# A change to a kernel

A Trainium2 kernel in raw Bass. Each change is traced through the code before it is run; then its result is given, and at the end why.

## The inputs

From the reference program:

~~~python
D_MODEL = 1024
BATCH = 1
SEQ = 256
DEPTH = 2
CHUNK = 64
QBLOCK = 128
HG_HEADS = 4
HG_DK = 128
HG_DV = 128
HG_WIDTH = HG_HEADS * HG_DK
SA_HEADS = 8
SA_DH = 64
SA_WIDTH = SA_HEADS * SA_DH
SA_LATENT = 128
IDX_HEADS = 4
IDX_DIM = 64
TOPK_MAX = 256
SB_HEADS = 8
SB_DH = 64
SB_WIDTH = SB_HEADS * SB_DH
N_BRANCH = 3
BRANCH_WIDTH = 512
D_FF = 2816
N_EXPERTS = 8
TOP_K_EXPERTS = 2
D_FF_EXPERT = 2816
N_DENSE = (DEPTH + 1) // 2
N_MOE = DEPTH // 2
PLE_DIM = 256
EPS = 1e-6
IN_SPLITS = (HG_WIDTH, HG_WIDTH, HG_HEADS * HG_DV, HG_HEADS * HG_DV,
             SA_WIDTH, SA_LATENT, IDX_HEADS * IDX_DIM, IDX_DIM, IDX_HEADS,
             SB_WIDTH, SB_WIDTH, SB_WIDTH, N_BRANCH * D_MODEL)
IN_WIDTH = sum(IN_SPLITS)
kernel_name = "hybrid_hgrn2_dsa_stickbreak_moe_block"
F32 = jnp.float32
_drawn_inputs = setup_inputs
def setup_inputs(seed: int = 0) -> dict:
    key = jax.random.key(seed)
    ks = jax.random.split(key, 24)
    D = D_MODEL
    def nrm(k, shape, fan_in):
        return jax.random.normal(k, shape, F32) * (fan_in ** -0.5)
    def gain(k, shape):
        return 1.0 + 0.02 * jax.random.normal(k, shape, F32)
    return {
        "x": jax.random.normal(ks[0], (BATCH, SEQ, D), F32),
        "p": jax.random.normal(ks[1], (DEPTH, BATCH, SEQ, PLE_DIM), F32),
        "lb_param": 0.1 * jax.random.normal(ks[2], (DEPTH, HG_WIDTH), F32),
        "norm_mix": gain(ks[3], (DEPTH, D)),
        "w_in": nrm(ks[4], (DEPTH, D, IN_WIDTH), D),
        "hg_onorm": gain(ks[5], (DEPTH, HG_DV)),
        "sa_cnorm": gain(ks[6], (DEPTH, SA_LATENT)),
        "sa_wk": nrm(ks[7], (DEPTH, SA_LATENT, SA_DH), SA_LATENT),
        "sa_wv": nrm(ks[8], (DEPTH, SA_LATENT, SA_DH), SA_LATENT),
        "w_branch": nrm(ks[9], (DEPTH, N_BRANCH, BRANCH_WIDTH, D), BRANCH_WIDTH),
        "w_out": nrm(ks[10], (DEPTH, D, D), D),
        "norm_ffn": gain(ks[11], (DEPTH, D)),
        "dense_wg": nrm(ks[12], (N_DENSE, D, D_FF), D),
        "dense_wu": nrm(ks[13], (N_DENSE, D, D_FF), D),
        "dense_wd": nrm(ks[14], (N_DENSE, D_FF, D), D_FF),
        "moe_router": nrm(ks[15], (N_MOE, D, N_EXPERTS), D),
        "moe_wg": nrm(ks[16], (N_MOE, N_EXPERTS, D, D_FF_EXPERT), D),
        "moe_wu": nrm(ks[17], (N_MOE, N_EXPERTS, D, D_FF_EXPERT), D),
        "moe_wd": nrm(ks[18], (N_MOE, N_EXPERTS, D_FF_EXPERT, D), D_FF_EXPERT),
        "norm_ple": gain(ks[19], (DEPTH, D)),
        "ple_gate": nrm(ks[20], (DEPTH, D, D), D),
        "ple_proj": nrm(ks[21], (DEPTH, PLE_DIM, D), PLE_DIM),
        "norm_final": gain(ks[22], (D,)),
    }
def setup_inputs(seed=0):
    import zlib
    import numpy as np
    out = dict(_drawn_inputs(seed))
    spreads = {}
    factors = {'lb_param': 5.36,
     'hg_onorm': 3.237,
     'sa_cnorm': 3.633,
     'norm_ple': 6.096,
     'norm_final': 2.832}
    for name, (base, spread) in spreads.items():
        noise = np.random.default_rng([zlib.crc32(name.encode()), seed]).standard_normal(out[name].shape)
        drawn = base * np.exp(spread * noise) if base else spread * noise
        out[name] = __import__('jax').numpy.asarray(drawn.astype(out[name].dtype))
    for name, factor in factors.items():
        out[name] = (out[name] * factor).astype(out[name].dtype)
    return out
~~~

## The kernel

This version passes the check below. Parts that the changes do not touch are left out, as marked.

~~~python
import concourse.bass as bass
from concourse import mybir
from contextlib import ExitStack
P = 128
SEQ, D = 256, 1024
DEPTH = 2
NT = SEQ // P
KC = D // P
WIDTH = 512
HG_H, SA_H, SB_H, DH, IDX_H = 4, 8, 8, 64, 4
TOPK = 64
FF = 2816
FS = 256
NS = FF // FS
NE = 8
Q = 32
NB = (3, 2, 3, 2, 3, 2, 3, 2)
CAPS = [Q * n for n in NB]
# ... lines 19 to 46 left out
MOE_ORDER += [("gate", 1, 0), ("gate", 1, 1), ("gate", 1, 2), ("down", 0, 0), ("gate", 1, 3), ("down", 1, 0), ("up", 1, 0),
              ("up", 1, 1), ("down", 2, 0), ("up", 1, 2), ("up", 1, 3), ("down", 3, 0)]
MOE_ORDER += [("gate", 2, 0), ("gate", 2, 1), ("gate", 2, 2), ("down", 4, 0), ("gate", 2, 3), ("down", 5, 0), ("up", 2, 0),
              ("up", 2, 1), ("up", 2, 2), ("up", 2, 3)]
MOE_ORDER += [("down", j, 0) for j in range(6, NS)]
# ... lines 52 to 63 left out
for last in range(M0 - WR, M0):
# ... lines 65 to 87 left out
def build(nc, x, p, lb_param, norm_mix, w_in, hg_onorm, sa_cnorm, sa_wk, sa_wv, w_branch, w_out,
# ... lines 89 to 94 left out
    with ctx:
        def sb(name, cols, dt=f32):
            return ctx.enter_context(nc.sbuf_tensor(name, [P, cols], dt))
        def sem(name):
            return ctx.enter_context(nc.semaphore(name))
# ... lines 100 to 115 left out
        ident, later, ones = sb("ident", P), sb("later", P), sb("ones", P)
# ... lines 117 to 125 left out
        psel = ahi[:, 4608:4864]
        biggest, spare, order = sb("biggest", 1, i32), sb("spare", 1), sb("expert_order", NE, u32)
        ps = ctx.enter_context(nc.psum_tensor("ps", [P, 8 * 512], f32))
        def bank(b, n=512, off=0):
            return ps[:, b * 512 + off:b * 512 + off + n]
# ... lines 131 to 149 left out
        T = ZHG + 4096
        def wk(off, n):
            return arena[:, off:off + n]
# ... lines 153 to 162 left out
        def u_nat(t):
            return wk(ZHG + 1024 + t * D, D)
        def onorm(layer):
            return gains[:, 6 * KC + layer:6 * KC + layer + 1]
        def gain(r, c):
            o = 2 * KC * (r % 3) + KC * (r // 3) + c
            return gains[:, o:o + 1]
# ... lines 170 to 187 left out
        hi_ready, lo_ready, gemm_done = sem("hi_ready"), sem("lo_ready"), sem("gemm_done")
        acc_out_act, acc_out_dve = sem("acc_out_act"), sem("acc_out_dve")
        squares, rstd_ready, u_ready = sem("squares"), sem("rstd_ready"), sem("u_ready")
        at_ready, at_hi, at_lo = sem("aT_ready"), sem("aT_hi"), sem("aT_lo")
        out_tile0, h_tile0 = sem("out_tile0"), sem("h_tile0_ready")
        h_half, merged_ready, down_half = sem("h_half_ready"), sem("merged_ready"), sem("down_half_done")
        ple_gate_ready, h_last, vt_psum = sem("ple_gate_ready"), sem("h_last_parts"), sem("vT_psum")
        router_landed = sem("router_landed")
        pe_step, act_step, dve_step = sem("pe_step"), sem("act_step"), sem("dve_step")
        even_heads = sem("even_heads")
        sb_sig, sb_masked = sem("sb_sig"), sem("sb_masked")
        c_squares, c_rstd, c_ready = sem("c_squares"), sem("c_rstd"), sem("c_ready")
        sa_relu, sa_neg_max, sa_exp = sem("sa_relu"), sem("sa_neg_max"), sem("sa_exp")
        hg_sig, hg_gsig, hg_gs, hg_x = sem("hg_sig"), sem("hg_gsig"), sem("hg_gs"), sem("hg_x")
        hg_ss, hg_rstd = sem("hg_ss"), sem("hg_rstd")
# ... lines 203 to 208 stand in the diff
        sel_ready, pos_done, pos_ready, total_done = (sem("sel_ready"), sem("pos_done"), sem("pos_ready"),
                                                      sem("total_done"))
        proj_done, proj_kept = sem("proj_done"), sem("proj_kept")
        last_combined, out_scaled = sem("last_combined"), [sem("out_scaled0"), sem("out_scaled1")]
        gate_tile0 = sem("gate_tile0")
        onehot, turned_out = sem("onehot"), sem("turned_places_out")
        gathered, x_act, x_dve = sem("gathered"), sem("x_out_act"), sem("x_out_dve")
        m_silu, m_ff, m_tr, m_fft = sem("moe_silu"), sem("moe_ff"), sem("moe_ffT_psum"), sem("moe_ffT")
        m_y, m_y_moved, order_ready = sem("moe_y"), sem("moe_y_moved"), sem("order_ready")
        spread, turned, combined, added = (sem("spread_places"), sem("places_turned"), sem("expert_combined"),
                                           sem("expert_added"))
        stored = sem("stored")
        o_landed, o_used, o_onehot, o_gathered, o_ct = (sem("over_landed"), sem("over_used"), sem("over_onehot"),
                                                        sem("over_gathered"), sem("over_combT"))
        o_tokens, o_up, o_silu, o_ff, o_tr = (sem("over_tokens"), sem("over_up"), sem("over_silu"), sem("over_ff"),
# ... lines 224 to 252 left out
        for j in range(1, NS):
            ORDER += [("up", j, 0), ("up", j, 1), ("down", j - 1, 0)]
        ORDER += [("down", NS - 1, 0)]
        def moe_granule(e, k):
# ... lines 257 to 261 left out
            if kind == "down":
# ... lines 263 to 266 left out
        def ff_granule(k, part, wg, wu, down):
            kind, j, q = ORDER[k]
            if kind == "down":
                return wide(down(j))
# ... lines 271 to 293 left out
        def upto(steps, layer, i):
            return layer * len(steps) + sum(s <= i for s in steps)
# ... lines 296 to 314 left out
        def up_bank(j):
            return 6 if j == 1 else 2
        def turned_bank(j):
            return 4 if j == 0 else 6 + j % 2
        LOGITS, COMB, SEL, POS = T, T + 32, T + 64, T + 96
        TOP, GAP = T + 128, T + 160
        SEL_RSTD = GAP + 52
        VO, FFTO = T + 3072, T + 4096
        SIL, FFN_, CPN, CSB, Y = T + 256, T + 512, T + 768, T + 1024, T + 1536
        SPREAD, YM = T + 256, T + 6656
        VT = T + 5120
        XG = T + 5120
        PT, PT_LO = (4096, 4096), (4096, 1536)
        sil, ff = ff_area[:, 0:768], ff_area[:, 768:1536]
        def row(e):
# ... lines 330 to 335 stand in the diff
            return slice(Q * i, Q * i + Q)
        def ffT(d, n=768, first=0):
            return ffT_area[:, 768 * (d % 2) + first:768 * (d % 2) + first + n]
        def rounds(e):
            return NB[e] - 1
        def round_no(e, d, n):
            return sum(PAIRS * rounds(f) for f in range(e)) + d * rounds(e) + n
        def sorting(first, n):
            return ffT_area[:, 1536 + first:1536 + first + n]
        def by_rank(first, e, t):
            return sorting(first + NE * t + RANK[e], 1)
        LAST_BANKS = (0, 1, 4, 5)
        PROJ_BANKS = (1, 3, 5, 7)
        def proj_sums(half, t=None):
            a = raw(PROJ_SLOT)[:, half * 1024:half * 1024 + 1024]
# ... lines 351 to 388 left out
        def _(sp):
# ... lines 390 to 462 left out
            for t in range(NT):
                sp.wait_ge(out_scaled[t], t + 1)
                sp.dma_start(out[0, t * P:(t + 1) * P, :], u_nat(t)).then_inc(stored, 16)
            sp.wait_ge(stored, 16 * NT)
        @block.gpsimd
        def _(pool):
# ... lines 469 to 473 left out
            link(pool.memset(ident[:, :], 0.0))
# ... lines 475 to 477 left out
            pool.affine_select(out=ident[:, :], in_=ident[:, :], compare_op=ALU.not_equal, fill=1.0,
# ... lines 479 to 483 left out
            def build_masks():
# ... lines 485 to 487 left out
                link(pool.tensor_copy(mf[:, 0:P], ident[:, :]))
# ... lines 489 to 538 left out
        def _(act):
            def copy(dst, src):
                return nc.scalar.activation(dst, src, ACT.Copy)
            def split_hi(ring, src, w):
                for o, v in zip(halves(whi, ring, w), halves(src, 0, w)):
                    copy(o, v).then_inc(hi_ready, 1)
# ... lines 545 to 568 left out
            def hi_of_transposes(kind, half, r=None):
                for b in range(2):
# ... lines 571 to 573 left out
                    if r is None:
                        copy(ahi[:, o:o + 512], src).then_inc(at_hi, 2)
                        continue
                    for i in range(2):
                        last = nc.scalar.activation(ahi[:, o + i * SEQ:o + (i + 1) * SEQ], src[:, i * SEQ:(i + 1) * SEQ], ACT.Copy,
                                                    scale=gain(r, 4 * half + 2 * b + i))
                    last.then_inc(at_hi, 2)
            def gate_of(layer, half):
                act.wait_ge(gemm_done, G_PLE0 + 2 * half + 3 if layer == 0 else M0 + N_MOE + 2 * half + 2)
                for t in range(NT):
                    nc.scalar.activation(wk(T + half * 1024 + t * 512, 512), bank(GATE[half] + t), ACT.Sigmoid,
                                         scale=rstd(3 * layer + 2, t)).then_inc(ple_gate_ready, 1)
            def sb_sigmoids(part, first):
                keep, beta = wk(K0 if part != 1 else K1, 1024), wk(BETA + 1024 * part, 1024)
                nc.scalar.activation(keep, bank(first, 1024), ACT.Sigmoid, scale=-SCALE).then_inc(sb_sig, 1)
                nc.scalar.activation(beta, bank(first, 1024), ACT.Sigmoid, scale=SCALE).then_inc(sb_sig, 1)
            def exps(layer, part):
                heads, n, off, col = SA_PARTS[part]
                act.wait_ge(sa_neg_max, 3 * layer + part + 1)
                for i in range(heads):
                    v = wk(PB + off + i * n, n)
                    last = nc.scalar.activation(v, v, ACT.Exp, bias=nmx[:, col + i:col + i + 1], scale=SCALE,
                                                accum_out=sums[:, col + i:col + i + 1])
                last.then_inc(sa_exp, 1)
            def mixer(layer, i):
                if i <= 21 and i != 13 or i >= 31:
                    act.wait_ge(pe_step, layer * N_STEPS + i + 1)
                if i == 0:
                    act.wait_ge(pool_consts, 5)
                    copy(wk(QT, 1024), bank(4, 1024)).then_inc(act_step, 1)
# ... lines 604 to 607 left out
                elif i in (4, 6, 8):
# ... lines 609 to 611 left out
                    copy(wk(dst, 1024), bank(first, 1024)).then_inc(act_step, 1)
                elif i == 5:
                    copy(wk(IQT, 512), bank(4))
                    copy(wk(IKT, 256), bank(5, 256)).then_inc(act_step, 1)
# ... lines 616 to 625 left out
                elif i == 10:
                    copy(ahi[:, 2048:3072], bank(4, 1024)).then_inc(act_step, 1)
                elif i == 11:
                    copy(wk(SQT, 1024), bank(6, 1024)).then_inc(act_step, 1)
                elif i == 12:
                    copy(wk(KT2, 512), bank(6)).then_inc(act_step, 1)
                elif i == 14:
                    exps(layer, 0)
                elif i in (16, 17, 18):
                    copy(wk((PT0, PT1[0], PT1[1])[i - 16], 1024), bank((4, 6, 4)[i - 16], 1024)).then_inc(act_step, 1)
                    if i == 16:
                        exps(layer, 2)
                elif i in (19, 20):
                    copy(sa_out(ahi, i - 19), sa_sum(i - 19)).then_inc(act_step, 1)
                elif i == 21:
                    nc.scalar.activation(wk(HF, 1024), bank(4, 1024), ACT.Sigmoid).then_inc(hg_sig, 1)
                    nc.scalar.activation(wk(HK, 1024), bank(4, 1024), ACT.Sigmoid, scale=-1.0).then_inc(hg_sig, 1)
                    copy(wk(HQ, 1024), bank(6, 1024)).then_inc(act_step, 1)
# ... lines 644 to 647 left out
                elif i == 32:
                    nc.scalar.activation(ahi[:, 4096:5120], bank(4, 1024), ACT.Copy, scale=onorm(layer)).then_inc(act_step, 1)
            def ffT_out(e, d, n):
                act.wait_ge(m_tr, round_no(e, d, n + 1))
                w = 384 if NB[e] == 3 or d == PAIRS - 1 else 512
                copy(ffT(d, w, 384 * n), bank(6, w)).then_inc(m_fft, 1)
# ... lines 654 to 657 left out
            for layer in range(DEPTH):
                base = layer * L1
                if layer == 0:
                    act.wait_ge(pool_consts, 2)
                    copy(lbt[:, 12:13], ident[:, 0:1])
# ... lines 663 to 671 left out
                for g in range(G_OUT):
                    if g in SLICE_DONE:
# ... lines 674 to 678 left out
                        if s == 5:
                            for t in range(NT):
                                last = nc.scalar.activation(zs(s, t), bank(b + t), ACT.Silu, scale=rstd(3 * layer, t))
                            last.then_inc(acc_out_act, 1)
                        elif s < 9:
                            nc.scalar.activation(zs(s, 0, SLICES[s][1]), bank(b, SLICES[s][1]), ACT.Copy,
                                                 scale=rstd(3 * layer, 0)).then_inc(acc_out_act, 1)
                        else:
# ... lines 687 to 691 left out
                            for t in range(NT):
                                last = nc.scalar.activation(zs(s, 0, 1024)[:, t * 512:(t + 1) * 512], bank(b + t), ACT.Sigmoid,
                                                            scale=rstd(3 * layer, t))
# ... lines 695 to 716 left out
                def hi_of_p():
                    act.wait_ge(pt_ready, layer + 1)
                    copy(ahi[:, PT[layer]:PT[layer] + 512], bank(6 + layer)).then_inc(pt_hi, 1)
                def vt_out(c, first=0, n=SEQ):
                    nc.scalar.activation(wk(VT + c * SEQ + first, n), bank(4 + c // 2, n, (c % 2) * SEQ + first), ACT.Copy,
                                         scale=gain(4, c)).then_inc(vt_act, 1)
# ... lines 723 to 747 left out
                if layer == 0:
                    for k, (kind, j, q) in enumerate(ORDER):
                        if kind == "up" and q == 1:
                            act.wait_ge(gemm_done, base + G_FF + k + 1)
                            if j == 0:
                                act.wait_ge(rstd_ready, 2)
                            if j == 3:
                                load_layer_consts(1)
                            for t in range(NT):
                                nc.scalar.activation(wk(DSIL + t * FS, FS), bank(up_bank(j) + t, FS), ACT.Silu,
                                                     scale=rstd(1, t)).then_inc(d_silu, 1)
                        i = turned_with(kind, j, q)
                        if i is not None:
                            act.wait_ge(d_tr, i + 1)
                            o = 2048 + 512 * (i % 2)
                            copy(ahi[:, o:o + 512], bank(turned_bank(i))).then_inc(d_thi, 1)
# ... lines 764 to 771 stand in the diff
                        last = nc.scalar.activation(wk(GAP + 10 + 2 * i, 2), wk(GAP, 2), ACT.Sigmoid, scale=sign)
                    last.then_inc(gap_exp, 1)
                    act.wait_ge(gathered, 1)
                    x_out(0, 6)
                    nc.scalar.activation(spare[:, :], ident[:, 0:1], ACT.Silu)
                    act.wait_ge(rstd_ready, 5)
                    for t in range(NT):
                        nc.scalar.activation(u_nat(t), h[:, t * D:(t + 1) * D], ACT.Copy, scale=rstd(4, t)).then_inc(v_nat, 1)
                    for e in range(NE):
                        q = e % 2
                        for k, (kind, j, part) in enumerate(MOE_ORDER):
                            n = M0 + e * PER_E + k
                            if kind == "gate" and part < rounds(e) and j > 0:
                                ffT_out(e, j - 1, part)
                            if kind == "gate" and part == 3:
                                act.wait_ge(gemm_done, n + 1)
                                nc.scalar.activation(sil[:, 0:row(e)], bank(0, row(e)), ACT.Silu).then_inc(m_silu, 1)
                            if kind == "down" and j in (7, 8)[0:rounds(e)]:
                                ffT_out(e, PAIRS - 1, j - 7)
                            if k == PER_E - 1:
# ... lines 792 to 794 left out
                                if NB[e] == 3:
                                    copy(wk(YM, 768)[0:96], bank(2, 768)[0:96]).then_inc(m_y, 1)
                                else:
                                    copy(wk(YM, 512), bank(2)).then_inc(m_y, 1)
                            if e == NE - 1 and K_PROJ <= k < K_PROJ + AHEAD:
                                convert(M0 + N_MOE + k - K_PROJ)
                            if e == NE - 1 and k == K_PROJ + 2:
                                act.wait_ge(gemm_done, M0 + LAST_IN_PROJ_SLOT + 1)
                                for i in range(2 * NT):
                                    act.wait_ge(proj_done, i // NT + 1)
                                    copy(proj_sums(i // NT, i % NT), bank(PROJ_BANKS[i])).then_inc(proj_kept, 1)
                                act.wait_ge(gemm_done, M0 + LAST_IN_ROWS_SLOT + 1)
                                load_gain_row(norm_final)
                            if kind == "down" and j == 4:
                                act.wait_ge(turned, e + 1)
                                rows = slice(0, 96 if NB[e] == 3 else P)
                                copy(turned_area[rows, :], bank(7, NT * P)[rows]).then_inc(turned_out, 1)
                            if kind == "down" and j == 5 and e == NE - 1:
# ... lines 813 to 818 stand in the diff
                            act.wait_ge(o_up, u + 1)
                            nc.scalar.activation(wk(SIL, FS), bank(0, FS), ACT.Silu).then_inc(o_silu, 1)
                        act.wait_ge(o_added, 2 * NE * NT)
                first = base + G_PLE0 if layer == 0 else M0 + N_MOE
                r = 3 * layer + 2
                if layer == 1:
                    convert(first + 1)
                hi_of_transposes("ple", 0, r)
                hi_of_transposes("ple", 1, r)
                if layer == 1:
                    convert(first + 2)
                norm_squares(h_half, h_ready(layer, "ffn", 1))
                convert(first + WR)
                convert(first + 1 + WR)
                act.wait_ge(rstd_ready, r + 1)
# ... lines 834 to 840 left out
                else:
                    for half in range(2):
                        for t in range(NT):
                            if half == 1:
                                act.wait_ge(*((gate_tile0, 1) if t == 0 else (gemm_done, first + 4)))
                                nc.scalar.activation(wk(T + 1024 + t * 512, 512), bank(GATE[1] + t), ACT.Sigmoid,
                                                     scale=rstd(3 * layer + 2, t)).then_inc(ple_gate_ready, 1)
# ... lines 848 to 853 left out
            nc.scalar.activation(u_nat(1)[:, 512:D], u_nat(1)[:, 512:D], ACT.Copy, scale=rstd(3 * DEPTH, 1)).then_inc(out_scaled[1], 1)
        @block.vector
        def _(dve):
# ... lines 857 to 874 left out
            def lo_of_transposes(kind, half, r=None):
                for b in range(2):
# ... lines 877 to 882 left out
                    for i in range(2):
                        a = slice(o + i * SEQ, o + (i + 1) * SEQ)
                        last = V.scalar_tensor_tensor(out=alo[:, a], in0=src[:, i * SEQ:(i + 1) * SEQ],
                                                      scalar=gain(r, 4 * half + 2 * b + i), in1=ahi[:, a].bitcast(f32),
# ... lines 887 to 1078 left out
            for layer in range(DEPTH):
# ... lines 1080 to 1148 left out
                if layer == 0:
# ... lines 1150 to 1153 left out
                    for k, (kind, j, q) in enumerate(ORDER):
# ... lines 1155 to 1162 left out
                        if kind == "down" and j == NS - 1:
# ... lines 1164 to 1171 left out
                else:
# ... lines 1173 to 1179 left out
                    def vt_out(t):
                        dve.wait_ge(vt_psum, 3 + t)
                        for c in range(6, 8):
                            V.tensor_scalar(wk(VT + c * SEQ + t * P, P), bank(4 + c // 2, P, (c % 2) * SEQ + t * P), gain(4, c), None,
# ... lines 1184 to 1213 left out
                    def place_by_rank(e):
                        for t in range(NT):
                            V.tensor_scalar(psel[:, t * P:(t + 1) * P], slots_iota[:, :], by_rank(POS_R, e, t),
                                            by_rank(SEL_R, e, t), ALU.is_equal, ALU.mult).then_inc(onehot, 1)
                    def place_tokens(e, done, weighted=False):
                        for t in range(NT):
                            V.tensor_scalar(psel[:, t * P:(t + 1) * P], slots_iota[:, :], col(POS + 16 * t, e),
# ... lines 1221 to 1228 left out
                    def sort_experts():
# ... lines 1230 to 1238 left out
                        for e in range(NE):
                            last = V.memset(sorting(CAP_R + RANK[e], 1), float(CAPS[e]))
# ... lines 1241 to 1256 left out
                    def spread_places(e):
                        for t in range(NT):
                            n, times = (96, 1) if NB[e] == 3 else (64, 2)
# ... lines 1260 to 1263 left out
                    def move_fourth(e, n):
# ... lines 1265 to 1267 left out
                        for b in range(3):
                            last = V.tensor_copy(wk(YM + 768, 256)[tile_rows(b)], bank(2, 256, 256 * b)[tile_rows(3)])
# ... lines 1270 to 1274 left out
                    def add_last_expert():
# ... lines 1276 to 1281 left out
                        with overflow(dve):
# ... lines 1283 to 1288 left out
                            with dve.Fori(0, 2) as lap:
# ... lines 1290 to 1298 left out
                                                    bank(6, 1024).rearrange("p (c s) -> p c s", c=KC),
                                                    gains[:, 3 * KC:4 * KC].unsqueeze(2).broadcast_to([P, KC, P]), ALU.mult)\
                                        .then_inc(o_tokens, 1)
                                    with dve.Fori(0, NS) as j:
                                        dve.wait_ge(o_silu, e * NS + j + 1)
                                        V.tensor_tensor(wk(FFN_, FS), wk(SIL, FS), bank(0, FS, FS), ALU.mult).then_inc(o_ff, 1)
                                        dve.wait_ge(o_tr, e * NS + j + 1)
                                        V.tensor_copy(wk(FFTO, 256), bank(4, 256)).then_inc(o_fft, 1)
                                        dve.wait_ge(o_used, e * (3 * NS + 1) + j * 3 + 4)
                                        V.tensor_tensor(wk(Y, 1024), wk(Y, 1024), bank(2, 1024), ALU.add).then_inc(o_y, 1)
                                        dve.wait_ge(o_y, e * NS + j + 1)
                                    for t in range(NT):
                                        dve.wait_ge(o_combined, e * 2 + t + 1)
                                        add_to_h(h[:, t * D:(t + 1) * D], bank(6, 1024)).then_inc(o_added, 1)
                                    dve.wait_ge(o_added, e * 2 + 2)
# ... lines 1314 to 1321 stand in the diff
                    dve.wait_ge(total_done, 1)
                    sort_experts()
                    for e in range(NE):
                        q = e % 2
                        for k, (kind, j, part) in enumerate(MOE_ORDER):
                            n = M0 + e * PER_E + k
                            if e > 0 and k in (2, 5):
                                add_expert(e - 1, k // 3)
                            if kind == "up" and part == 3:
                                dve.wait_ge(m_silu, e * PAIRS + j + 1)
                                dve.wait_ge(gemm_done, n + 1)
                                V.tensor_tensor(ff[:, 0:row(e)], sil[:, 0:row(e)], bank(4, row(e)), ALU.mult).then_inc(m_ff, 1)
                            if e == NE - 1 and K_PROJ <= k < K_PROJ + AHEAD:
                                convert(M0 + N_MOE + k - K_PROJ)
                            if e == NE - 1 and k == PER_E - 1:
                                add_last_expert()
                            if kind == "down" and j == 1 and e + 1 < NE:
                                dve.wait_ge(gathered, 2 * (e + 1))
                                place_by_rank(e + 1)
                            if kind == "down" and j == 2 and e == 0:
                                dve.wait_ge(gap_exp, 1)
                                for i, o in enumerate((one, two)):
                                    w = by_tile(GAP + 10 + 2 * i, 1, 1).broadcast_to([P, NT, NE])
                                    last = V.tensor_tensor(o, o, w, ALU.mult)
                                link(last)
                                link(V.tensor_tensor(by_tile(COMB, 8, 16), one, two, ALU.add))
                                for i, o in enumerate((ranked(ONE_R), ranked(TWO_R))):
                                    w = by_tile(GAP + 10 + 2 * i, 1, 1).broadcast_to([P, NT, NE])
                                    last = V.tensor_tensor(o, o, w, ALU.mult)
                                link(last)
                                link(V.tensor_tensor(sorting(COMB_R, 2 * NE), sorting(ONE_R, 2 * NE), sorting(TWO_R, 2 * NE), ALU.add))
                            if kind == "down" and j == 3:
                                if e > 0:
                                    dve.wait_ge(turned, e)
                                spread_places(e)
                            if kind == "down" and j == 5 and e == NE - 1:
                                lo_of_p()
                            if kind == "down" and j == 7 and e + 1 < NE:
                                dve.wait_ge(gathered, 2 * e + 4)
                                x_out(e + 1)
                            if k == PER_E - 1 and NB[e] == 3:
                                move_fourth(e, n)
                first = base + G_PLE0 if layer == 0 else M0 + N_MOE
                r = 3 * layer + 2
                lo_of_transposes("ple", 0, r)
                if layer == 1:
                    convert(first + 1)
                lo_of_transposes("ple", 1, r)
                if layer == 1:
                    convert(first + 2)
                convert(first + WR)
                convert(first + 1 + WR)
                def gated(half, t=None):
                    n, o = (1024, half * 1024) if t is None else (512, half * 1024 + t * 512)
                    if layer == 0:
                        dve.wait_ge(gemm_done, first + 1)
# ... lines 1378 to 1393 left out
                else:
                    convert(first + 2 + WR)
                    dve.wait_ge(gain_row_landed, 16)
                    for half in range(2):
                        for t in range(NT):
# ... lines 1399 to 1401 left out
                            V.scalar_tensor_tensor(out=u_nat(t)[:, o], in0=h[:, t * D + half * 512:t * D + half * 512 + 512],
# ... lines 1403 to 1406 left out
            V.tensor_scalar(u_nat(0), u_nat(0), rstd(3 * DEPTH, 0), None, ALU.mult).then_inc(out_scaled[0], 1)
            dve.wait_ge(rstd_ready, 3 * DEPTH + 2)
            V.tensor_scalar(u_nat(1)[:, 0:512], u_nat(1)[:, 0:512], rstd(3 * DEPTH, 1), None, ALU.mult).then_inc(out_scaled[1], 1)
        @block.tensor
        def _(pe):
# ... lines 1412 to 1460 left out
            def transpose_half(kind, half, src):
                for b in range(2):
                    for c in range(2):
                        for t in range(NT):
                            last = TE.transpose(bank(T_BANKS[kind][half] + b, P, c * SEQ + t * P), src(4 * half + 2 * b + c, t),
                                                ident[:, :])
# ... lines 1467 to 1497 left out
            def transpose_blocks(src, n, first):
                for k in range(n):
                    last = TE.transpose(bank(first, P, k * P), wk(src + k * P, P), ident[:, :])
                return last
            def mixer(layer, i):
                if i == 0:
                    pe.wait_ge(acc_out_act, upto(ACT_OUT, layer, 1))
                    pe.wait_ge(acc_out_dve, upto(DVE_OUT, layer, 1))
                    for s in range(2):
                        for c in range(4):
                            for t in range(NT):
                                last = TE.transpose(bank(4 + 2 * s, P, c * SEQ + t * P),
                                                    zs(s, t)[:, c * P:(c + 1) * P], ident[:, :])
# ... lines 1511 to 1525 left out
                elif i == 5:
# ... lines 1527 to 1529 left out
                    for t in range(NT):
                        for c in range(2):
                            TE.transpose(bank(4, P, c * SEQ + t * P), zs(2, t)[:, P * (c + 1):P * (c + 2)], ident[:, :])
                        for r in range(2):
                            last = TE.matmul(bank(5, P, t * P)[head_rows(r)], zs(2, t)[:, 384:448], ident[:, :],
# ... lines 1535 to 1558 left out
                elif i == 11:
# ... lines 1560 to 1564 left out
                    for t in range(NT):
                        for c in range(4):
                            TE.transpose(bank(6, P, c * SEQ + t * P), zs(4, t)[:, c * P:(c + 1) * P], ident[:, :])
                        last = TE.transpose(bank(4, P, t * P), zs(2, t)[:, 0:P], ident[:, :])
# ... lines 1569 to 1604 left out
                elif i == 21:
# ... lines 1606 to 1609 left out
                    for s, first in ((6, 4), (5, 6)):
                        for c in range(HG_H):
                            for t in range(NT):
                                last = TE.transpose(bank(first, P, c * SEQ + t * P),
                                                    zs(s, t)[:, c * P:(c + 1) * P], ident[:, :])
# ... lines 1615 to 1647 left out
                elif i == 32:
                    after_dve(layer, 31)
                    for k in range(HG_H):
                        for t in range(NT):
                            last = TE.transpose(bank(4, P, k * SEQ + t * P), wk(HGS + t * 512 + k * P, P), ident[:, :])
                last.then_inc(pe_step, 1)
            def keep_busy(n, b=5):
                for _ in range(n):
                    TE.transpose(bank(b, P), ident[:, :], ident[:, :])
            def keep_dense(n, b=0):
                for _ in range(n):
                    TE.matmul(bank(b, P), ident[:, :], ident[:, :], start=True, stop=True)
# ... lines 1660 to 1663 left out
            TE.transpose(bank(4, 2 * KC), gain_rows[0:2 * KC, :], ident[0:2 * KC, 0:2 * KC]).then_inc(gains_turned, 1)
# ... lines 1665 to 1669 left out
            TE.transpose(bank(4, rows, 64), gain_rows[0:rows, :], ident[0:rows, 0:rows]).then_inc(gains_turned, 1)
            for layer in range(DEPTH):
# ... lines 1672 to 1702 left out
                def turn_p():
                    pe.wait_ge(p_landed, 16 * (layer + 1))
                    for c in range(2):
                        for t in range(NT):
                            last = TE.transpose(bank(6 + layer, P, c * SEQ + t * P),
                                                wk(PNAT + t * PLE + c * P, P), ident[:, :])
# ... lines 1709 to 1714 left out
                def turn_tile(t):
                    for b in range(2):
                        for c in range(2):
                            o = t * D + (4 + 2 * b + c) * P
                            last = TE.transpose(bank(T_BANKS["moe"][1] + b, P, c * SEQ + t * P), h[:, o:o + P], ident[:, :])
# ... lines 1720 to 1759 left out
                if layer == 0:
# ... lines 1761 to 1764 left out
                    def turn_ff(i):
# ... lines 1766 to 1768 left out
                        for c in range(2):
                            for t in range(NT):
                                last = TE.transpose(bank(turned_bank(i), P, c * SEQ + t * P),
                                                    wk(DFF + t * FS + c * P, P), ident[:, :])
# ... lines 1773 to 1795 left out
                else:
# ... lines 1797 to 1801 left out
                    pe.wait_ge(vt_act, 8)
                    pe.wait_ge(vt_dve, 4)
                    router_products(1, range(4, 8)).then_inc(router_done, 1)
                    keep_dense(4)
                    pe.wait_ge(sel_ready, 2)
                    s0, s1 = wk(SEL, NE), wk(SEL + 16, NE)
                    both = wk(SEL, 32).rearrange("p (t k) -> p t k", k=16)[:, :, 0:NE]
                    TE.matmul(bank(1, 2 * NE).rearrange("p (t k) -> p t k", k=NE), later[:, :], both, start=True, stop=False)
                    TE.matmul(bank(1, NE, 8), ones[:, :], s0, start=False, stop=True).then_inc(pos_done, 1)
                    TE.matmul(bank(4, NE), ones[:, :], s0, start=True, stop=False)
                    TE.matmul(bank(4, NE), ones[:, :], s1, start=False, stop=True).then_inc(total_done, 1)
                    keep_dense(3)
                    def gather_rank(e, half, b=7):
                        for c in range(4):
                            for t in range(NT):
# ... lines 1817 to 1822 stand in the diff
                            if t == 0:
                                last.then_inc(begun, 1)
                        last.then_inc(done, 1)
                    def turn_places(e):
                        n = 96 if NB[e] == 3 else P
                        for t in range(NT):
                            last = TE.transpose(bank(7, P, t * P)[0:n], wk(SPREAD + t * P, n), ident[:, :])
                        last.then_inc(turned, 1)
                    def combine(e, t, banks):
                        for half in range(2):
                            rows = slice(0, 96) if NB[e] == 3 else slice(64 * half, 64 * half + 64)
                            y = wk(YM + 512 * half, 512) if NB[e] == 3 else wk(YM, 512)
                            last = TE.matmul(bank(banks[half]), turned_area[rows, t * P:t * P + P], y[rows], start=True, stop=True)
                        return last
                    def narrow_products(e, first, tokens, weights, width, start, stop):
                        long, short = width // 2, width // 4
                        def one(i, b, o, at, n, start):
                            return TE.matmul(o[tile_rows(i)], tokens(b), weights[:, at:at + n], start=start, stop=stop,
                                             skip_group_check=True)
                        if NB[e] == 2:
# ... lines 1843 to 1852 left out
                    def up_granule(e, n, part, first, width):
                        pe.wait_ge(*landed_when(n))
                        for c in range(2):
                            x = tokens_x(e, 2 * part + c, CAPS[e])
                            last = narrow_products(e, first, lambda b: x[:, b * Q:b * Q + Q], piece_of(n, c)[:, 0:width],
                                                   width, part == 0 and c == 0, part == 3 and c == 1)
                        last.then_inc(gemm_done, 1)
                    def ffT_block(e, j, c, b):
                        at, whole = 2 * (j % 4) + c, 4 if j < 8 else 3
                        if NB[e] == 2:
                            col = P * (at % whole) + 64 * (at // whole) + Q * b
                        else:
                            col = P * at + Q * b if at < 6 else P * (2 * b + at - 6) + 3 * Q
                        return ffT(j // 4, Q, col)
# ... lines 1867 to 1877 left out
                    def transpose_ff(e, d, round):
# ... lines 1879 to 1884 left out
                        tokens, fourth = ident[:, 0:96], ident[:, 96:P]
                        if NB[e] == 2:
                            for r in range(4 if d < PAIRS - 1 else 3):
                                last = TE.transpose(o[r], ff[:, r * P:(r + 1) * P], ident[:, :])
                        elif d < PAIRS - 1:
                            for r in range(3):
                                last = TE.transpose(o[r], ff[:, (3 * round + r) * P:(3 * round + r + 1) * P], ident[:, :])
# ... lines 1892 to 1894 left out
                        else:
                            TE.matmul(o[0][:, 0:96], ff[:, 512:512 + P], tokens, start=True, stop=True)
                            TE.matmul(o[1][0:64, 0:96], ff[:, 640:704], tokens, start=True, stop=True)
                            for b, y in enumerate((0, 192, 512)):
                                TE.matmul(o[1][64:P, b * Q:b * Q + Q], ff[:, y:y + 64], fourth, start=True, stop=True)
                            for b, y in enumerate((0, 192, 512)):
                                last = TE.matmul(o[2][:, b * Q:b * Q + Q], ff[:, y + 64:y + 192], fourth, start=True, stop=True)
                        last.then_inc(m_tr, 1)
                    pe.wait_ge(onehot, 2)
                    for half in range(2):
                        for c in range(4):
                            for t in range(NT):
                                o = t * D + (4 * half + c) * P
                                last = TE.matmul(bank(6 + half, CAPS[0], c * CAPS[0]), h[:, o:o + P], wk(SPREAD + t * P, CAPS[0]),
                                                 start=t == 0, stop=t == 1)
                        last.then_inc(gathered, 1)
                    for e in range(NE):
                        q = e % 2
                        for k, (kind, j, part) in enumerate(MOE_ORDER):
                            n = M0 + e * PER_E + k
                            if kind != "down":
                                if kind == "gate" and j == 0 and part in (0, 2):
                                    pe.wait_ge((x_act, x_dve)[part // 2], e + 1)
# ... lines 1918 to 1922 left out
                                if e > 0 and k in (1, 4):
                                    t = k // 3
                                    if t == 0:
                                        pe.wait_ge(m_y, e)
                                        if NB[e - 1] == 3:
                                            pe.wait_ge(m_y_moved, sum(n == 3 for n in NB[:e]))
# ... lines 1929 to 1940 left out
                            d = j // 4
                            pe.wait_ge(m_fft, round_no(e, d, 1 if j == 8 else rounds(e)))
                            if j == 0 and e > 0:
                                pe.wait_ge(added, NT * e)
                            down_granule(e, n, j)
                            if j in (6, 7)[0:rounds(e)]:
                                transpose_ff(e, PAIRS - 1, j - 6)
                            if j == 4:
                                pe.wait_ge(spread, e + 1)
                                turn_places(e)
                            if j == 5 and e == NE - 1:
                                pe.wait_ge(turned_out, NE)
                                turn_p()
                            if j in (6, 7) and e + 1 < NE:
                                if j == 6:
# ... lines 1956 to 1964 stand in the diff
                    combine(NE - 1, 1, LAST_BANKS[2:4]).then_inc(last_combined, 1)
                    with overflow(pe):
                        with pe.Fori(0, 2) as lap, pe.Fori(0, NE) as ex:
                            e = lap * NE + ex
                            pe.wait_ge(o_onehot, e * 4 + 4)
                            comb_transposed(o_ct, o_used)
                            pe.wait_ge(v_nat, NT)
                            for half in range(2):
                                for c in range(4):
                                    for t in range(NT):
                                        last = TE.matmul(bank(6 + half, P, c * P), u_nat(t)[:, (4 * half + c) * P:(4 * half + c + 1) * P],
                                                         psel[:, t * P:(t + 1) * P].bitcast(f32), start=t == 0, stop=t == 1)
                                last.then_inc(o_gathered, 1)
                            with pe.Fori(0, NS) as j:
                                pe.wait_ge(o_tokens, e * 2 + 2)
# ... lines 1980 to 1990 left out
                                for c in range(2):
                                    last = TE.transpose(bank(4, P, c * P), wk(FFN_ + c * P, P), ident[:, :])
# ... lines 1993 to 2059 left out
~~~

## The check

Each version is built for the chip and then run in the instruction-level simulator with its race detector on. The run must end, and the outputs must be finite and agree with the reference within bounds. A version can fail by a data race, a semaphore race, a deadlock, NaN or inf, wrong values, a read of memory that it has not written, or a refusal by the build. The simulator fills memory that was never written with NaN and refuses most reads of bytes that still belong to an earlier tile. The race detector takes semaphore waits and drains, with what follows from them, as order. Queue order serves between TensorE's matmuls and transposes, except in the row-tile case below; on another engine it does not order a compute instruction's write after an earlier compute instruction's read, whatever the distance. It also counts as data races, when nothing orders them, two engines on one PSUM bank and 32-partition quadrant, reads included; two matmuls from different row tiles of one tiling mode into one bank and quadrant; and two Pool instructions in which different Q7 cores both read or both write the same 16 partitions, the cores being counted from each operand's start partition. A wait on an engine's compute instruction covers its earlier compute instructions. Most reads of SBUF or PSUM bytes last written under another tensor's name are refused, padding included.

## Change 1, to the kernel above

~~~diff
--- before.py
+++ after.py
@@ -203,6 +203,7 @@
         d_silu, d_ff, d_tr, d_thi, d_tlo = (sem("dense_silu"), sem("dense_ff"), sem("dense_ffT"),
                                             sem("dense_ffT_hi"), sem("dense_ffT_lo"))
         pt_ready, pt_hi, pt_lo = sem("pT_ready"), sem("pT_hi"), sem("pT_lo")
+        x_kept = sem("gathered_rows_kept")
         vt_act, vt_dve = sem("vT_act"), sem("vT_dve")
         v_nat = sem("v_natural")
         router_done, gap, gap_exp = sem("router_done"), sem("gap"), sem("gap_exp")
@@ -330,6 +331,8 @@
             return 768 if NB[e] == 3 else 512
         def tokens_x(e, chunk, n):
             return wk(XG + (e % 2) * 768 + chunk * CAPS[e], n)
+        def x_natural(e):
+            return wk(XG + (e % 2) * 768, 512)
         def x_half_of(e, half):
             return tokens_x(e, 4 * half, 4 * CAPS[e])
         def tile_rows(i):
@@ -764,8 +767,9 @@
                         convert(base + G_FF + k + WR)
                 else:
                     def x_out(e, b):
+                        pitch = CAPS[e] if NB[e] == 3 else P
                         for c in range(4):
-                            last = nc.scalar.activation(tokens_x(e, c, CAPS[e]), bank(b, CAPS[e], c * CAPS[e]), ACT.Copy, scale=gain(4, c))
+                            last = nc.scalar.activation(tokens_x(e, c, CAPS[e]), bank(b, CAPS[e], c * pitch), ACT.Copy, scale=gain(4, c))
                         last.then_inc(x_act, 1)
                     act.wait_ge(gap, 1)
                     for i, sign in enumerate((-1.0, 1.0)):
@@ -813,6 +817,12 @@
                                 hi_of_p()
                             if kind == "down" and j == 6 and e + 1 < NE:
                                 act.wait_ge(gathered, 2 * e + 3)
+                                if NB[e + 1] == 3:
+                                    x_out(e + 1, 7)
+                                else:
+                                    copy(x_natural(e + 1), bank(7)).then_inc(x_kept, 1)
+                            if kind == "down" and j == 7 and e + 1 < NE and NB[e + 1] == 2:
+                                act.wait_ge(gathered, 2 * e + 4)
                                 x_out(e + 1, 7)
                     with overflow(act):
                         with act.Fori(0, 2 * NE * NS) as u:
@@ -1314,8 +1324,9 @@
                                 move_on(sorting(COUNT, NE))
                     def x_out(e):
                         gains_of = gains[:, 2 * KC + KC + 4:2 * KC + KC + 8]
-                        V.tensor_tensor(x_half_of(e, 1).rearrange("p (c s) -> p c s", c=4),
-                                        bank(7, 4 * CAPS[e]).rearrange("p (c s) -> p c s", c=4),
+                        x = bank(7, 4 * CAPS[e]).rearrange("p (c s) -> p c s", c=4) if NB[e] == 3 else \
+                            bank(7).rearrange("p (c s) -> p c s", c=4)[:, :, 64:P]
+                        V.tensor_tensor(x_half_of(e, 1).rearrange("p (c s) -> p c s", c=4), x,
                                         gains_of.unsqueeze(2).broadcast_to([P, 4, CAPS[e]]), ALU.mult).then_inc(x_dve, 1)
                     dve.wait_ge(gathered, 2)
                     x_out(0)
@@ -1817,6 +1828,17 @@
                                 last = TE.matmul(bank(b, CAPS[e], c * CAPS[e]), u_nat(t)[:, (4 * half + c) * P:(4 * half + c + 1) * P],
                                                  psel[:, t * P:t * P + CAPS[e]].bitcast(f32), start=t == 0, stop=t == 1)
                         last.then_inc(gathered, 1)
+                    def gather_rows(e):
+                        for t in range(NT):
+                            for i in range(4):
+                                last = TE.matmul(bank(7)[tile_rows(i)], psel[:, t * P + Q * (i % 2):t * P + Q * (i % 2) + Q].bitcast(f32),
+                                                 u_nat(t)[:, i // 2 * 512:i // 2 * 512 + 512], start=t == 0, stop=t == 1,
+                                                 skip_group_check=True)
+                        last.then_inc(gathered, 1)
+                    def turn_rows(e):
+                        for c in range(4):
+                            last = TE.transpose(bank(7, P, c * P), x_natural(e)[:, c * P:c * P + P], ident[:, :])
+                        last.then_inc(gathered, 1)
                     def comb_transposed(done, begun):
                         for t in range(NT):
                             last = TE.transpose(bank(5, P, t * P), wk(CPN + t * P, P), ident[:, :])
@@ -1956,9 +1978,14 @@
                                     pe.wait_ge(v_nat, NT)
                                     pe.wait_ge(onehot, 2 * e + 4)
                                     pe.wait_ge(turned_out, e + 1)
+                                elif NB[e + 1] == 3:
+                                    pe.wait_ge(x_act, e + 2)
                                 else:
-                                    pe.wait_ge(x_act, e + 2)
-                                gather_rank(e + 1, j - 6)
+                                    pe.wait_ge(x_kept, sum(n == 2 for n in NB[:e + 2]))
+                                if NB[e + 1] == 3:
+                                    gather_rank(e + 1, j - 6)
+                                else:
+                                    (gather_rows if j == 6 else turn_rows)(e + 1)
                     pe.wait_ge(m_y, NE)
                     pe.wait_ge(proj_kept, 2 * NT)
                     combine(NE - 1, 0, LAST_BANKS[0:2]).then_inc(last_combined, 1)
~~~

### Trace

**Step 1. The hunks in order.**
1. Adds the semaphore `x_kept`.
2. Adds `x_natural(e)`: 512 columns at `XG + (e % 2) * 768`.
3. ACT `x_out(e, b)`: the PSUM pitch becomes `CAPS[e]` for `NB[e] == 3` and 128 otherwise.
4. ACT at down j=6: three-block experts keep `x_out(e + 1, 7)`; two-block ones copy bank 7 to `x_natural` and increment `x_kept`. At down j=7, two-block ones wait for `gathered` 2e+4 and run `x_out(e + 1, 7)`.
5. DVE `x_out(e)`: for two blocks it reads columns 64 to 127 of each 128-column group of bank 7.
6. PE gains `gather_rows` (matmuls into the four 32-partition strips of bank 7) and `turn_rows` (four transposes of `x_natural` into bank 7).
7. PE at down j=6 and j=7 chooses between the old and new forms; the j=7 wait becomes `x_kept` for two blocks.

**Step 2. Which trips change.** `NB = (3, 2, 3, 2, 3, 2, 3, 2)`, so `e + 1` is 1, 3, 5 or 7 on the new path, with `CAPS` 64. Expert 0 is gathered into banks 6 and 7 by the unchanged code: ACT takes `x_out(0, 6)` and DVE takes bank 7.

**Step 3. Arithmetic of `gather_rows`.** For i = 0..3 the stationary operand is `psel[:, t*P + 32*(i%2)]`, 32 columns wide, and the moving operand is `u_nat(t)` columns `i//2*512`, 512 wide. The output is [32, 512], one bank wide. Strips 0 and 1 hold tokens 0–31 and 32–63 of the first 512 features; strips 2 and 3 hold the same tokens for the second 512.

Does `start=t == 0` in four strips of one bank clear a neighbour's sums? The Trainium skill's PSUM page gives the zero region as the bank times the quadrants written, so each strip clears only its own. The strips are column tiles of one row span (K = 128), not different row tiles, and that page lets column tiles share a bank. Operands are fp32 in SBUF and the output is PSUM, which is legal.

**Step 4. Arithmetic of `turn_rows`.** `x_natural(e)[:, c*P:c*P+P]` transposed gives partition = feature within the chunk, with columns 0–63 the tokens of chunk c and 64–127 the tokens of chunk 4+c. ACT reads `bank(b, 64, c * 128)` with `gain(4, c)` into chunk c. DVE reads `[:, :, 64:P]` of the 512-column view with gains 4..7 into `x_half_of(e, 1)`, chunks 4..7. Shapes on DVE are [128, 4, 64] throughout, with one tensor input from PSUM. Values come out as intended.

**Step 5. Is `x_natural` overwritten while PE reads it?** For e+1 = 1 it spans XG+768 to XG+1280, exactly the bytes of `tokens_x(1, 0..7)`. PE reads it in `turn_rows`, whose last transpose increments `gathered` to 2e+4. Both writers wait for that: ACT by `act.wait_ge(gathered, 2 * e + 4)` and DVE by its own `dve.wait_ge(gathered, 2 * e + 4)`. The ACT copy itself follows `gathered` 2e+3, which comes after PE's earlier up products of expert e-1 from the same slot. `YM` at T+6656 lies past the end at T+6400. These bytes hold.

**Step 6. Counts.** For e = 0: `gathered` is 2 after expert 0, 3 after `gather_rows`, 4 after `turn_rows`; the waits are 3 and 4. `x_kept` waits for `sum(n == 2 for n in NB[:2])` = 1, then 2 at e = 2, and 4 at e = 6. For e = 1 the next expert is three-block, and PE waits for `x_act` 3: experts 0, 1 and 2 have given one each. `place_by_rank(2)` waits for `gathered` 4, which covers the matmuls reading `psel`. All agree.

**Step 7. Can the later ACT `x_out` deadlock?** At e = 0, ACT at j=6 waits for `gathered` 3 and copies. At j=7 it first does `ffT_out(0, PAIRS - 1, 0)`, fed by PE's `transpose_ff` at j=6, then waits for `gathered` 4. PE at j=7 does its second `transpose_ff`, waits for `x_kept` 1, and turns. `ffT_out` of round 1 is at ACT j=8, after `x_out`, and PE's j=8 needs only the first of the two rounds, round 0 (`1 if j == 8`). The inner waits of `transpose_ff` are left out; the printed lines form no cycle.

**Step 8. PE writes to bank 7 against readers.** Before j=6, `turned_out` e+1 covers the ACT copy of `turn_places`, and PE's waits on `x_act` and `x_dve` at gate 0 of expert e cover the earlier token reads. Between `gather_rows` and `turn_rows`, `x_kept` covers ACT's copy. The next writer of bank 7 comes after `x_act` and `x_dve` of the next expert. TensorE against the others is ordered.

**Step 9. The two readers of bank 7 against each other.** Formerly, for every later expert, ACT read the first half at `gathered` 2e+3, PE waited for `x_act`, gathered the second half, and DVE read at 2e+4. So ACT's read preceded DVE's through PE. Does that chain survive for two blocks?

At e = 0 the new ACT lines are `act.wait_ge(gathered, 2 * e + 4)` and `x_out(e + 1, 7)`: four activations on bank 7, all 128 partitions, after `gathered` reaches 4. DVE's lines are `dve.wait_ge(gathered, 2 * e + 4)` and `x_out(e + 1)`, also bank 7, all 128 partitions, after the same 4. PE's `x_kept` wait covers only the `x_natural` copy. ACT's `x_out` waits on no `x_dve`, and DVE's waits on no `x_act`; PE consumes both only afterwards. The bodies of both functions are printed without waits.

The columns are disjoint (0–63 against 64–127 of each group), but the PSUM page says that a ScalarE read and a VectorE read of one bank and quadrant collide even at disjoint columns, with wrong data. The check also counts such reads as a data race. The chain is gone, and the fault recurs at e = 2, 4 and 6.

**Step 10. Forecast.** The arithmetic, counts and SBUF order hold, and no operand looks illegal. The ACT and DVE reads of bank 7 after `turn_rows` for expert 1 are unordered on every schedule, released by the same semaphore value. A data race by PSUM bank conflict is the first failure expected; a build refusal is the small remaining alternative.

Verdict before the run: it fails with a data race (chance of passing: 4 in 100).

### Result

The version failed with a data race.

~~~text
PsumBankConflict: PSUM bank conflict (core 0): Activation READ(ps) and the earlier DVE READ(ps) both use PSUM bank 7, partitions 0-31, and nothing orders them: the earlier instruction is DVE instruction #731 and engine Activation is only synchronized with DVE instructions through #730.
Prior Instruction I-5421 : DVE TensorTensor wait:S[gathered]>=4 out=[dt.float32@arena_set+24576:[[26880, 128], [1, 256]]] in=[dt.float32@ps_set+3648:[[4096, 128], [128, 4], [1, 64]], dt.float32@gains_set+28:[[50, 128], [1, 4], [0, 64]]] op=AluOpType.mult  update:S[x_out_dve]++1
Current Instruction I-3736 : ACT Activation wait:S[gathered]>=4 out=[dt.float32@arena_set+24320:[[26880, 128], [1, 64]]] in=[dt.float32@ps_set+3584:[[4096, 128], [1, 64]], 0, dt.float32@gains_set+24:[[50, 128], [1, 1]], 0] func=ActivationFunctionType.Copy 
~~~

## Trying a fix

Step 9 found this fault: the DVE TensorTensor (#731) and the ACT Activation both wait only for gathered>=4 and read bank 7. The repair can order one read after the other; a DVE wait for x_act e + 2 does so for experts 1, 3, 5 and 7.

~~~diff
--- before.py
+++ after.py
@@ -1370,4 +1370,5 @@
                             if kind == "down" and j == 7 and e + 1 < NE:
                                 dve.wait_ge(gathered, 2 * e + 4)
+                                dve.wait_ge(x_act, e + 2)
                                 x_out(e + 1)
                             if k == PER_E - 1 and NB[e] == 3:
~~~

Experts 0 to e + 1 each give one x_act, so e + 2 covers all four ACT reads. ACT reaches x_out without a printed wait on this DVE step, and three-block experts already meet the count through PE, so no deadlock is expected. The remaining risk is a left-out wait or a second conflict hidden behind the first, such as in the strip matmuls; the printed lines suggest neither. Chance of passing: 87 in 100.

The patched version passed the check.

The pass confirms that waiting for `x_act` e + 2 removes the conflict and that the check finds no second fault behind it; the patched version was not run on a chip. The patch cures the fault. For three-block experts the wait adds no order that PE had not already given. It gives up only the overlap of the two reads of bank 7, which had to go. Making ACT wait for `x_dve` instead was not tried.

## Why change 1 failed

The rule that decides is in the check and in the Trainium skill's PSUM page: no two engines on one bank and quadrant at once, reads included. Before the change PE kept it, by waiting for ACT's `x_act` before it gathered the half that DVE then read. A chip would be harmed too if the reads overlap: that page measured ScalarE and VectorE reads colliding even at disjoint columns, with wrong data. This kernel on a chip: not run.

The trace in hindsight. Step 9 decided it, and its finding holds: the message confirms the pair, the bank and expert 1. The recurrence at e = 2, 4 and 6 follows from `NB`, but no run showed it separately. Step 7 rested in part on the left-out inner waits of `transpose_ff`, and it says so. Step 8's "The next writer of bank 7 comes after" rested on left-out lines without saying so, since the banks of the `combine` at k = 1 and 4 are not printed. The patched version's pass settles, in the simulator, the doubts about operands, counts, values and deadlock.

To carry over. When a PSUM read is moved to a later increment of a semaphore, list the other engines' accesses to the same bank and quadrant, those at other columns and those that only read included, and check that a chain of waits orders each of them against the moved read. Two engines released by the same value are not ordered by it.
